# A change to a kernel

A Trainium2 kernel in raw Bass. Each change is traced through the code before it is run; then its result is given, and at the end why.

## The inputs

From the reference program:

~~~python
D_MODEL = 1024
BATCH = 1
SEQ = 128
DEPTH = 2
DEC_BATCH = 1
DEC_SEQ = 256
PAST_LEN = 128
GRID_W = 64
EPS = 1e-6
N_EVEN = (DEPTH + 1) // 2
N_ODD = DEPTH // 2
ML_HEADS = 4
ML_DK = 128
ML_DV = 128
ML_CHUNK = 64
MLA_HEADS = 8
MLA_Q_RANK = 384
MLA_KV_RANK = 256
MLA_NOPE = 64
MLA_ROPE = 32
MLA_V = 64
ATTN_BLOCK = 128
ROPE_BASE = 10000.0
SSD_HEADS = 8
SSD_P = 64
SSD_GROUPS = 2
SSD_N = 128
SSD_CHUNK = 64
GDN_HEADS = 4
GDN_DK = 128
GDN_DV = 128
GDN_CHUNK = 64
CONV_W = 5
MOE_GROUPS = 4
MOE_PER_GROUP = 8
MOE_EXPERTS = MOE_GROUPS * MOE_PER_GROUP
MOE_TOPK = 2
MOE_FF = 256
ML_W = ML_HEADS * ML_DK
MLA_OUT = MLA_HEADS * MLA_V
EVEN_SPLIT = [ML_W, ML_W, ML_HEADS * ML_DV, ML_HEADS * ML_DV, 2 * ML_HEADS, 2 * ML_HEADS,
              MLA_Q_RANK, MLA_KV_RANK, MLA_ROPE]
IN_EVEN = sum(EVEN_SPLIT)
OUT_EVEN = ML_HEADS * ML_DV + MLA_OUT
SSD_W = SSD_HEADS * SSD_P
SSD_BC = SSD_GROUPS * SSD_N
SSD_CONV_CH = SSD_W + 2 * SSD_BC
GDN_W = GDN_HEADS * GDN_DK
~~~

The reference program's inputs, by name, type and shape:

~~~text
x_prompt: float32 [1, 128, 1024]
x_sample: float32 [1, 256, 1024]
c: float32 [1, 1024]
cache_mla_kv: float32 [1, 1, 128, 256]
cache_mla_krope: float32 [1, 1, 128, 32]
state_mlstm_C: float32 [1, 1, 2, 4, 128, 128]
state_mlstm_n: float32 [1, 1, 2, 4, 128]
state_mlstm_m: float32 [1, 1, 2, 4]
state_ssd: float32 [1, 1, 2, 8, 64, 128]
state_gdn: float32 [1, 1, 2, 4, 128, 128]
c_ctx: float32 [1024]
ada_w: float32 [2, 1024, 6144]
ada_b: float32 [2, 6144]
norm_mix: float32 [2, 1024]
norm_ffn: float32 [2, 1024]
w_in_even: float32 [1, 1024, 2736]
ml_i_bias: float32 [1, 2, 4]
ml_f_bias: float32 [1, 2, 4]
ml_norm: float32 [1, 4, 128]
mla_q_norm: float32 [1, 384]
mla_w_uq: float32 [1, 384, 768]
mla_kv_norm: float32 [1, 256]
mla_w_ukv: float32 [1, 256, 1024]
w_out_even: float32 [1, 1024, 1024]
w_in_odd: float32 [1, 1024, 3616]
ssd_conv_w: float32 [1, 5, 1024]
ssd_conv_b: float32 [1, 1024]
ssd_dt_bias: float32 [1, 2, 8]
ssd_A_log: float32 [1, 2, 8]
ssd_D: float32 [1, 8]
ssd_norm: float32 [1, 512]
gdn_conv_w: float32 [1, 5, 1536]
gdn_conv_b: float32 [1, 1536]
gdn_dt_bias: float32 [1, 2, 4]
gdn_A_log: float32 [1, 2, 4]
gdn_norm: float32 [1, 128]
w_out_odd: float32 [1, 1024, 1024]
moe_w_group: float32 [2, 1024, 4]
moe_b_group: float32 [2, 4]
moe_w_expert: float32 [2, 1024, 32]
moe_b_expert: float32 [2, 32]
moe_w_gate: float32 [2, 32, 1024, 256]
moe_w_up: float32 [2, 32, 1024, 256]
moe_w_down: float32 [2, 32, 256, 1024]
norm_final: float32 [1024]
~~~

## The kernel

This version passes the check below. Parts that the changes do not touch are left out, as marked.

~~~python
from contextlib import ExitStack
import numpy as np
import concourse.bass as bass
from concourse import mybir
F32 = mybir.dt.float32
I32 = mybir.dt.int32
U32 = mybir.dt.uint32
ALU = mybir.AluOpType
ACT = mybir.ActivationFunctionType
AX = mybir.AxisListType.X
P = 128
D = 1024
KD = D // P
PROMPT, SAMPLE = 128, 256
T = PROMPT + SAMPLE
# ... lines 16 to 20 left out
Q_RANK, KV_RANK, NOPE, ROPE, MLA_H = 384, 256, 64, 32, 8
QK_DIM = NOPE + ROPE
# ... lines 23 to 32 left out
Z_S, XBC, DT, QKV, Z_G, GA = 0, 512, 1536, 1552, 3088, 3600
# ... lines 34 to 42 left out
HALF = EXPERTS // 2
DOUBLES = 2
AHEAD = 3
BUFFERS = 6
# ... lines 47 to 54 left out
BANKS = 8
RING = 3
SLOT = 4096
LANDING = RING
# ... lines 59 to 80 left out
FIRST_CONSTS = 2 * P
# ... lines 82 to 252 left out
def plan_weights():
# ... lines 254 to 257 left out
    items += [("even", n, last[n]) for n in (0, 1, 4, 2, 3, 5)]
# ... lines 259 to 261 left out
    items += [("odd", n, last[n]) for n in (3, 4, 7, 5, 1, 2, 0, 6)]
# ... lines 263 to 266 left out
def build(nc, a, o):
# ... lines 268 to 271 left out
    weight_at = {(w, what): n for n, (w, what, _) in enumerate(weights)}
    units = scan_units()
    es = ExitStack()
    with es:
        sems = {}
        def S(name):
            if name not in sems:
                sems[name] = es.enter_context(nc.semaphore(name))
            return sems[name]
        def sb(name, shape, dt=F32):
            return es.enter_context(nc.sbuf_tensor(name, shape, dt))
# ... lines 283 to 285 left out
        psum = es.enter_context(nc.psum_tensor("psum", [P, BANKS, 512], F32))
        full = [S(f"bank{b}_full") for b in range(BANKS)]
        free = [S(f"bank{b}_read") for b in range(BANKS)]
        def bank(*job):
            return psum[:, job_at[job] % BANKS, :]
        def computed(*job):
            n = job_at[job]
            return full[n % BANKS], n // BANKS + 1
        def taken(*job):
            n = job_at[job]
            return free[n % BANKS], n // BANKS + 1
# ... lines 297 to 336 left out
        ring = sb("ring", [P, RING, SLOT])
# ... lines 338 to 378 left out
        def carve(n, at=None):
            if at is None:
                at = used[0]
                used[0] += n
            assert at + n <= room, (at, n, room)
            used[1] = max(used[1], at + n)
            return arena[:, at:at + n]
# ... lines 386 to 389 left out
        ring_words = ring[:].rearrange("p r n -> p (r n)")
# ... lines 391 to 395 left out
        buffers[3] = (ring[:, 2, :].rearrange("p (w k f) -> p w k f", w=2, k=KD),
                      ring[:, 1, down_words:].rearrange("p (j d) -> p j d", j=2))
# ... lines 398 to 480 left out
        spin, sp, lg, cb, tot, ecb, etot, edif, ncb = (
            carve(72).rearrange("p (d c h) -> p d c h", d=2, c=TILES) for _ in range(9))
# ... lines 483 to 495 left out
        passing, lasting = (ring[:, 1, :], ring[:, 2, :]), (carve(4096), ring[:, 0, :])
# ... lines 497 to 508 left out
            return slice(BLOCK * h, BLOCK * h + BLOCK)
        def packed(ap):
            return ap[:, 0:4 * BLOCK]
        def on_diagonal(u):
            return heads(AT[u], 4)[:, :, 0:BLOCK]
        def crossing(u, h):
            at_ = P * h + BLOCK
            return AT[u][blocks[units[u][0]], at_:at_ + BLOCK]
        EB = [[passing[0][:, 512 * n:512 * n + 512] for n in two] for two in ((0, 1), (2, 3), (4, 0))]
        h0 = flat[:, TILES * 512:TILES * 512 + 1024].rearrange("p (d i n) -> p d i n", d=2, i=4)
        hflat = hT[:].rearrange("p k t -> p (k t)")
        gk = hflat[:, 0:1536].rearrange("p (c n) -> p c n", c=TILES)
        gv = hflat[:, 1536:3072].rearrange("p (c n) -> p c n", c=TILES)
        skip = flat[:, 0:TILES * 512].rearrange("p (c n) -> p c n", c=TILES)
        ysum = conv[:, 0:4, :].rearrange("p i t -> p (i t)")[:, 0:1536].rearrange("p (c n) -> p c n", c=TILES)
        ogsum = conv[:, 16:20, :].rearrange("p i t -> p (i t)")[:, 0:1536].rearrange("p (c n) -> p c n", c=TILES)
        def sm(at, n):
            return small[:, at:at + n]
        li = sm(0, 24).rearrange("p (d c h) -> p d c h", d=2, c=TILES)
        lf = sm(24, 24).rearrange("p (d c h) -> p d c h", d=2, c=TILES)
        tf = sm(48, 24).rearrange("p (d c h) -> p d c h", d=2, c=TILES)
        bcum = sm(72, 24).rearrange("p (d c h) -> p d c h", d=2, c=TILES)
        btot = sm(96, 24).rearrange("p (d c h) -> p d c h", d=2, c=TILES)
        rr = sm(120, 24).rearrange("p (d c h) -> p d c h", d=2, c=TILES)
        mst = sm(144, 16).rearrange("p (s d h) -> p s d h", s=2, d=2)
        emq, dec, wk, aexp, nmr = (sm(at_, 24).rearrange("p (q d h) -> p q d h", q=3, d=2) for at_ in (0, 24, 48, 160, 232))
        mx, mxa, den, den2 = (sm(at_, 8).rearrange("p (d h) -> p d h", d=2) for at_ in range(256, 288, 8))
        ms12 = sm(200, 12)
        ms3 = sm(212, 3)
        ms6 = sm(216, 3)
        nb, rs, rsi, nbm = (sm(at_, FLIGHT) for at_ in range(220, 232, FLIGHT))
        parts_at = mods_beside()
        block = es.enter_context(nc.Block())
        def every(eng):
            count = {}
            def done(ins, name):
                count[name] = count.get(name, 0) + 1
                ins.then_inc(S(name), 1)
                eng.wait_ge(S(name), count[name])
            def take(ins, *job):
                sem, n = taken(*job)
                ins.then_inc(sem, 1)
                eng.wait_ge(sem, n)
            return done, take
        def overflow_flag(eng, l):
            eng.wait_ge(S("flag"), l + 1)
            return eng.value_load(flag[0:1, l:l + 1], min_val=0, max_val=1)
        def overflow(eng, l):
            return eng.If(overflow_flag(eng, l))
        @block.sync
        def _(sp):
            sp.dma_start(cst[:, 0:FIRST_CONSTS], a["consts"][:, 0:FIRST_CONSTS]).then_inc(S("x_in"), 16)
            for c in range(TILES):
                src = a["x_prompt"][0] if c == 0 else a["x_sample"][0, (c - 1) * P:c * P, :]
                sp.dma_start(x_rows[:, c, :], src).then_inc(S("x_in"), 16)
            sp.dma_start(early[:], a["early"]).then_inc(S("early_in"), 16)
            ring_full = [S(f"ring{n}_full") for n in range(RING)]
            def load(n):
                kind, what, _ = weights[n]
                slot = landing if n == LANDING else ring[:, n % RING, :]
                arrived = S("landing_full") if n == LANDING else ring_full[n % RING]
                if (kind, what) == ("out", (1, 0)):
                    for u in (4, 5):
                        sp.wait_ge(*taken("Y1", u))
                if (kind, what) == ("out", (1, 1)):
                    for u in (4, 5):
                        sp.wait_ge(*computed("NU", u))
                if n > LANDING:
                    sp.wait_ge(*computed(*weights[n - RING][2]))
                if kind == "ada":
                    l, i, half = what
                    src = a["ada_w"][l].rearrange("(p k) n -> p k n", k=KD)[:, 4 * half:4 * half + 4, i * D:(i + 1) * D]
                    dst = slot.rearrange("p (k n) -> p k n", k=4)
                elif kind == "out":
                    l, half = what
                    w = a["w_out_even" if l == 0 else "w_out_odd"][0]
                    src = w.rearrange("(k p) n -> p k n", p=P)[:, :, 512 * half:512 * half + 512]
                    dst = slot.rearrange("p (k n) -> p k n", k=KD)
                elif kind == "even":
                    w = a["w_in_even"][0].rearrange("(p k) n -> p k n", k=KD)
# ... lines 589 to 594 stand in the diff
                    if what < 7:
                        n0, width = ODD_COLS[what]
                        src = w[:, :, n0:n0 + width]
                    else:
                        sp.dma_start(dst[:, :, 0:16], w[:, :, DT:DT + 16]).then_inc(ring_full[n % RING], 16)
                        src, dst = w[:, :, GA:GA + 16], dst[:, :, 16:32]
                sp.dma_start(dst, src).then_inc(arrived, 16)
            def expert_weights(l):
                return [a[n][l] for n in ("moe_w_gate", "moe_w_up", "moe_w_down")]
            kind_ = "gathered_"
            def gate_up_in(l, n, e, which=(0, 1)):
                if n >= BUFFERS:
                    sp.wait_ge(S(f"{kind_}gu_computed"), PAIRS * l + UNIT_OF[n - BUFFERS] + 1)
                arrived = S(f"{kind_}gu{n % BUFFERS}_in")
                for w in which:
                    src = expert_weights(l)[w][bass.ds(e, 1)].rearrange("e (p k) f -> p (e k) f", k=KD)
                    if n % BUFFERS != PATCHED:
                        sp.dma_start(buffers[n % BUFFERS][0][:, w], src).then_inc(arrived, 16)
                        continue
                    for k0, k1, at_ in patch_gu:
                        sp.dma_start(at_[:, w], src[:, k0:k1, :]).then_inc(arrived, 16)
            def down_in(l, n, e):
                if n >= BUFFERS:
                    sp.wait_ge(S(f"{kind_}y1_computed"), PAIRS * l + UNIT_OF[n - BUFFERS] + 1)
                arrived = S(f"{kind_}dn{n % BUFFERS}_in")
                src = expert_weights(l)[2][bass.ds(e, 1)].rearrange("e (p j) d -> p (e j) d", j=2)
                if n % BUFFERS != PATCHED:
                    sp.dma_start(buffers[n % BUFFERS][1], src).then_inc(arrived, 16)
                    return
                for j in range(2):
                    sp.dma_start(patch_down[j], src[:, j, :]).then_inc(arrived, 16)
            def fixed(n):
                return HALF * (n % 2) + n // 2
            def known(u):
                which = sorted(set(UNITS[u]))
                return [(n, fixed(n)) for n in which]
            def chosen(l, u):
                which = sorted(set(UNITS[u]))
                at = [n - 2 * AHEAD if u < AHEAD + DOUBLES else DOUBLES + HALF * (n % 2) + u - DOUBLES for n in which]
                return [(n, sp.value_load(expert_id[0:1, l, e:e + 1], min_val=0, max_val=EXPERTS - 1)) for n, e in zip(which, at)]
            def dense_experts(l):
                wg, wu, wd = expert_weights(l)
                kind = f"dense{l}_"
                def load_expert(e):
                    for w, m in ((0, wg), (1, wu)):
                        sp.dma_start(dense_gu[:, w], m[bass.ds(e, 1)].rearrange("e (p k) f -> p (e k) f", k=KD))\
                          .then_inc(S(f"{kind}gu_in"), 16)
                    return lambda: sp.dma_start(dense_dn, wd[bass.ds(e, 1)].rearrange("e (p j) d -> p (e j) d", j=2))\
                        .then_inc(S(f"{kind}dn_in"), 16)
                load_expert(0)()
                with sp.Fori(1, EXPERTS) as e:
                    sp.wait_ge(S(f"{kind}gu_computed"), e * 2)
                    down = load_expert(e)
                    sp.wait_ge(S(f"{kind}y_computed"), e * 6)
                    down()
            def moe(l):
                sp.wait_ge(*taken("mod", l, 3))
                with nc.allow_non_contiguous_dma(reason="one column per slice"):
                    for j in range(2):
                        sp.dma_start(shift_dram[l][j].rearrange("k p -> p k"), modT[:, l, 3, :, j]).then_inc(S("shift_out"), 16)
                if l == 0:
                    sp.wait_ge(*taken("pv", TILES - 1, MLA_H // 2 - 1))
                    sp.wait_ge(S("even_out"), 80)
                else:
                    sp.wait_ge(*computed("mT", 7))
                    sp.wait_ge(S("odd_out"), 64)
                sp.wait_ge(S("shift_out"), 32 * (l + 1))
                for j in range(2):
                    sp.dma_start(shift_rows[j], shift_dram[l][j].rearrange("k p -> (k p)").partition_broadcast(P))\
                        .then_inc(S("shift_in"), 16)
                for n, e in known(0):
                    gate_up_in(l, n, e)
                for n, e in known(0):
                    down_in(l, n, e)
                patched, in_wide = UNITS[2]
                gate_up_in(l, patched, fixed(patched))
                sooner, later = UNITS[1][::-1] if l == 0 else UNITS[1]
                gate_up_in(l, sooner, fixed(sooner))
                if l == 0:
                    sp.wait_ge(*computed("o", l, 3))
# ... lines 675 to 716 left out
                for c in range(TILES):
                    for w in range(2):
                        at = w * T + c * P
                        sp.dma_start(ysel[w][:, c], y_dram[l][at:at + P, :]).then_inc(S(f"chosen{c}_in"), 16)
            n_even = weight_at[("odd", 3)]
            for n in range(n_even):
                load(n)
                if n == 2 * MODS_FIRST:
                    sp.dma_start(cst[:, FIRST_CONSTS:], a["consts"][:, FIRST_CONSTS:]).then_inc(S("tables_in"), 16)
# ... lines 726 to 732 left out
        def _(pool):
            count = [0]
            def small_load(dst, src):
                pool.dma_start(dst, src).then_inc(S("small_in"), 16)
# ... lines 737 to 739 left out
            with nc.allow_non_contiguous_dma(reason="small vectors"):
# ... lines 741 to 790 left out
                        if n >= 2:
                            scatter(n - 2)
                    scatter(PAIRS - 2)
                pool.wait_ge(*taken("tb", 0))
                pool.dma_start(o["krope"][0, 0], tail[:, 0, KPE0:KPE0 + ROPE]).then_inc(S("even_out"), 16)
                for u in range(2):
                    for half in range(2):
                        pool.wait_ge(*taken("CU", u, half))
                for d in range(2):
                    pool.dma_start(o["C"][0, 0, d].rearrange("h k v -> k h v"),
                                   mlC[:, 0, d, :, 0:P]).then_inc(S("even_out"), 16)
                pool.dma_start(o["m"][0, 0].rearrange("d h -> (d h)").unsqueeze(0),
                               mst[0:1, 0, :, :].rearrange("p d h -> p (d h)")).then_inc(S("even_out"), 16)
                pool.wait_ge(S("even_norms"), 1)
                pool.dma_start(o["kv"][0, 0], ckn[:, 0, :]).then_inc(S("even_out"), 16)
                gathered(0)
                pool.wait_ge(*x_ready(2))
                pool.dma_start(gssd, along(a["ssd_norm"][0])).then_inc(S("odd_in"), 16)
                pool.dma_start(ggdn, along(a["gdn_norm"][0])).then_inc(S("odd_in"), 16)
                pool.wait_ge(S("l2_done"), 1)
                for d in range(2):
                    pool.dma_start(h0[:, d], a["state_ssd"][0, 0, d].rearrange("(i g) q n -> (g q) i n", g=2))\
                        .then_inc(S("odd_in"), 16)
                pool.wait_ge(S("conv_tile"), CONV_TILES)
                for d in range(2):
                    pool.dma_start(Sg[:, 1, d, :].rearrange("p (h v) -> p h v", h=4),
                                   a["state_gdn"][0, 0, d].rearrange("h k v -> k h v")).then_inc(S("gdn_in"), 16)
                pool.wait_ge(*taken("tx", TILES - 1))
                for c in range(TILES):
                    ins = nc.gpsimd.tensor_tensor(heads(skip[:, c, :], 8), heads(xN[:, c, :], 8),
                                                  bc(dskip[:], 2, [P, 8, SSD_P]), ALU.mult)
                ins.then_inc(S("skip"), 1)
                pool.wait_ge(S("odd_in"), 64)
                pool.wait_ge(*taken("zg", TILES - 1))
                gate = zg.rearrange("p c (h n) -> p (c h) n", h=4)
                nc.gpsimd.tensor_tensor(gate, gate, bc(ggdn, 1, [P, 12, P]), ALU.mult).then_inc(S("gate_gain"), 1)
                for d in range(2):
                    pool.dma_start(o["n"][0, 0, d].rearrange("h k -> k h"), n_out[:, d]).then_inc(S("even_out"), 16)
                for d in range(2):
                    pool.wait_ge(*taken("SU", d))
                    pool.dma_start(o["gdn"][0, 0, d].rearrange("h k v -> k h v"),
                                   Sg[:, 0, d, :].rearrange("p (h v) -> p h v", h=4)).then_inc(S("odd_out"), 16)
                    pool.wait_ge(*taken("hT", d))
                    pool.dma_start(o["ssd"][0, 0, d].rearrange("(i g) q n -> (g q) i n", g=2),
                                   hsO[:, d, :].rearrange("p (i n) -> p i n", i=4)).then_inc(S("odd_out"), 16)
                gathered(1)
                pool.wait_ge(S("gathered_turned"), turns(1, PAIRS - 2))
                pool.dma_start(final_row, along(a["norm_final"])).then_inc(S("final_gain_in"), 16)
                for c in range(TILES):
                    pool.wait_ge(S("y_rows"), 2 * (c + 1))
                    dst = o["yp"][0] if c == 0 else o["ys"][0, (c - 1) * P:c * P, :]
                    pool.dma_start(dst, mix[:].rearrange("p k t -> p (k t)")[:, c * D:(c + 1) * D]).then_inc(S("out"), 16)
                pool.wait_ge(S("odd_out"), 64)
                pool.wait_ge(S("out"), 16 * TILES)
                pool.wait_ge(S("even_out"), 112)
        SMALL = 16 * build.n_small
        @block.tensor
        def _(pe):
            at = [0]
            mm = nc.tensor.matmul
            def issue(*job):
                assert jobs[at[0]] == job, (jobs[at[0]], job)
                n = at[0]
                at[0] += 1
                if n >= BANKS:
                    pe.wait_ge(free[n % BANKS], n // BANKS)
                return psum[:, n % BANKS, :]
            def keep_busy(out, n):
                width = out.shape[-1]
                for _ in range(n):
                    mm(out, ident, cst[:, 0:width], start=True, stop=True)
            def ready(ins, *job):
                n = job_at[job] if job else at[0] - 1
                ins.then_inc(full[n % BANKS], 1)
            ring_count = [0] * RING
            ring_at = [0]
            def weight(kind, what):
                n = ring_at[0]
                assert weights[n][0:2] == (kind, what), (weights[n], kind, what)
                ring_at[0] += 1
                if n == LANDING:
# ... lines 872 to 879 stand in the diff
                for k in range(n):
                    if first_of == 0:
                        pe.wait_ge(S("h_even" if k % 2 == 0 else "h_odd"), k // 2 + 1)
                    elif first_of is not None:
                        pe.wait_ge(S("h"), k + 1)
                    ins = mm(out, lhs(k), rhs(k), start=(k == 0), stop=(k == n - 1))
                return ins
            def tok(c):
                return slice(c * P, (c + 1) * P)
            pe.wait_ge(S("x_in"), 16 * (TILES + 1))
            for k in range(KD):
                b = issue("xt", k)
                for c in range(TILES):
                    ins = nc.tensor.transpose(b[:, tok(c)], x_rows[:, c, k::KD], ident)
                ready(ins)
            def modulate(name, l, i):
                if name == "mod_rows":
                    b = issue(name, l, i)
                    for k in range(KD):
# ... lines 899 to 905 stand in the diff
                            ins = mm(b[at_:at_ + 32, 0:256], sil[:, k, :], w[:, k % 4, cols],
                                     start=(k == 0), stop=(k == KD - 1), tile_position=(0, at_))
                    ready(ins)
                else:
                    b = issue(name, l, i)
                    pe.wait_ge(*taken("mod_rows", l, i))
                    for r in range(2):
                        ins = nc.tensor.transpose(b[:, r * P:(r + 1) * P], mod_rows[:, r * P:(r + 1) * P], ident)
                    ready(ins)
            def beside(*job):
                for one in parts_at.get(job, []):
                    modulate(*one)
            def norm(n):
                b = issue("ss", n)
                for k in range(KD):
                    pe.wait_ge(S("squares"), KD * (n // 2) + k + 1)
                    if n == 0:
                        ins = mm(b[:, 0:T], ones, hT[:, k, :], start=(k == 0), stop=(k == KD - 1))
                        continue
                    for c in range(TILES):
                        ins = mm(b[:, c:c + 1], hT[:, k, tok(c)], ones[:, 0:1], start=(k + c == 0),
                                 stop=(k + c == KD + TILES - 2))
                ready(ins)
                if n:
                    b = issue("rs", n)
                    pe.wait_ge(S("token_scale"), 2)
                    for c in range(TILES):
                        ins = nc.tensor.transpose(b[:, tok(c)], rs_col[:, c:c + 1].to_broadcast([P, P]), ident)
                    ready(ins)
            norm(0)
            pe.wait_ge(S("silu_c"), 1)
            for l, i in MOD_PARTS[:MODS_FIRST]:
                modulate("mod_rows", l, i)
                modulate("mod", l, i)
            for n, name in ((0, "qT"), (1, "kT")):
# ... lines 941 to 946 stand in the diff
                for h in range(4):
                    ins = nc.tensor.transpose(b[:, tok(h)], col(h).to_broadcast([P, P]), ident)
                ready(ins)
            def four(b, lhs, rhs):
                for h in range(4):
                    ins = mm(b[:, tok(h)], lhs(h), rhs(h), start=True, stop=True)
                ready(ins)
            def two_heads(b, half, lhs, rhs):
                for n in range(2):
                    ins = mm(b[:, n * (P + 1):(n + 1) * (P + 1)], lhs(2 * half + n), rhs(2 * half + n), start=True, stop=True)
                ready(ins)
            def cumulate(n, lf_, tri, width):
                pe.wait_ge(S("log_decay"), n + 1)
                b = issue("cum", n)
                for d in range(2):
                    mm(b[:, d * width:(d + 1) * width], tri[d], lf_[:, d].rearrange("p c h -> p (c h)"),
                       start=True, stop=True)
                ready(mm(b[:, 2 * width:4 * width], ones, lf_.rearrange("p d c h -> p (d c h)"), start=True, stop=True))
            def even_rows(name, c, w, width=512):
                b = issue(name, c)
                ready(contract(b[:, 0:width], lambda k: hT[:, k, tok(c)], lambda k: w[:, k, 0:width], KD))
            def maxima(pair):
                pe.wait_ge(S("r"), 1)
                for u in (2 * pair, 2 * pair + 1):
                    d, c = units[u]
                    spread(issue("R", u), lambda h: rr[:, d, c, h:h + 1])
            def stabilisers(pair):
                pe.wait_ge(S("neg_m"), pair + 1)
                for u in (2 * pair, 2 * pair + 1):
                    d = units[u][0]
                    spread(issue("MR", u), lambda h: nmr[:, pair, d, h:h + 1])
            w = wview(weight("even", 4))
            for c in range(TILES):
                even_rows("ta", c, w)
            w = wview(weight("even", 2))
            even_rows("vN", 0, w)
            pe.wait_ge(S("small_in"), SMALL)
            pe.wait_ge(S("tables_in"), 16)
            b = issue("cols")
            ready(nc.tensor.transpose(b[:, 0:P], rows, ident))
            cumulate(0, lf, cum01, 12)
            even_rows("vN", 1, w)
            maxima(0)
            even_rows("vN", 2, w)
            stabilisers(0)
            maxima(1)
            pe.wait_ge(*taken("kT", 3))
            for c in range(TILES):
                b = issue("kN", c)
                for h in range(4):
                    ins = nc.tensor.transpose(b[:, tok(h)], kT[:, h, tok(c)], ident)
                ready(ins)
            w = wview(weight("even", 3))
            even_rows("oN", 0, w)
            stabilisers(1)
            maxima(2)
            even_rows("oN", 1, w)
            stabilisers(2)
            even_rows("oN", 2, w)
            w = wview(weight("even", 5))
            for c in range(TILES):
                even_rows("tb", c, w, IN_EVEN - 5 * 512)
            for pair in range(3):
                two = [(u, *units[u]) for u in (2 * pair, 2 * pair + 1)]
                sequence, moves_on = pair > 0, pair < 2
                for u, d, c in two[:1 + sequence]:
                    four(issue("SK", u), lambda h: kT[:, h, tok(c)], lambda h: qT[:, h, tok(c)])
                beside("N1", 2 * pair, 0)
                pe.wait_ge(*taken("vN", 2))
                for u, d, c in two:
                    for half in range(2):
                        b = issue("N1", u, half)
                        pe.wait_ge(*taken("SK", u if sequence else 0))
                        two_heads(b, half, lambda h: ST[d][:, tok(h)], lambda h: vN[:, c, h, :])
                if sequence:
                    for u, d, c in two:
                        for half in range(2):
                            b = issue("N2", u, half)
                            if pair == 1:
                                pe.wait_ge(S("n_start"), 1)
# ... lines 1027 to 1035 left out
            for n, src in enumerate((tail[:, 0], None, tail[:, 1], tail[:, 2])):
                src = kpin[:, 0:QK_DIM] if src is None else src[:, KPE0 - NOPE:KPE0 + ROPE]
                ins = nc.tensor.transpose(b[0:QK_DIM, tok(n)], src, ident)
# ... lines 1039 to 1046 left out
            for k in range(2):
                b = issue("kvT", k)
                for n, src in enumerate((ckn[:, 0], kvpast, ckn[:, 1], ckn[:, 2])):
                    ins = nc.tensor.transpose(b[:, tok(n)], src[:, tok(k)], ident)
# ... lines 1051 to 1133 left out
            def project_out(l):
# ... lines 1135 to 1157 left out
                for src, last in ((rB, False), (squares_ffn[(KD - 1) % 2], True)):
# ... lines 1159 to 1162 left out
                    for c in range(TILES):
                        ins = mm(b[:, c:c + 1], src[:, tok(c)], ones[:, 0:1], start=(not last and c == 0),
# ... lines 1165 to 1167 left out
            def ranks(l):
                b = issue("ct", l)
                keep_busy(b, 1)
# ... lines 1171 to 1180 left out
            def first_rows(l):
                for half in range(2):
                    b = issue("h0", l, half)
                    if half == 0:
                        keep_busy(b, 2)
# ... lines 1186 to 1207 left out
            def clear_banks(which):
                for n in range(at[0] - BANKS, at[0]):
                    if n % BANKS in which:
                        pe.wait_ge(free[n % BANKS], n // BANKS + 1)
            def gathered(l):
                kind = "gathered_"
                def turn(q):
# ... lines 1215 to 1217 left out
                    for k in range(KD):
                        ins = nc.tensor.transpose(psum[:, k // 4, tok(k % 4)], hrow[q % 2][:, tok(k)], ident)
                    ins.then_inc(S(f"{kind}turned"), 1)
                def gate_up(q):
# ... lines 1222 to 1230 left out
                    for k in range(KD):
                        for h in range(2):
                            half = slice(CAP * h, CAP * h + CAP)
                            ins = mm(psum[half, 2 + s, :].rearrange("p (w f) -> p w f", w=2), hg[s][:, k, half],
# ... lines 1235 to 1237 left out
                def turn_act(q):
# ... lines 1239 to 1241 left out
                    for j in range(2):
                        ins = nc.tensor.transpose(psum[:, 4, tok(j)], act_n[q % 2][:, j::2], ident)
                    ins.then_inc(S(f"{kind}act_turned"), 1)
                def down(q):
# ... lines 1246 to 1249 left out
                    for n, name in ((0, "ya"), (1, "yb")):
                        if q:
                            pe.wait_ge(S(kind + name), PAIRS * l + q)
                        for j in range(2):
                            for h in range(2):
                                half = slice(CAP * h, CAP * h + CAP)
                                ins = mm(psum[half, 5 + n, :], act_s[s][:, j, half],
# ... lines 1257 to 1274 left out
                keep_busy(psum[:, 7, :], 3)
# ... lines 1276 to 1280 left out
            def dense(l):
# ... lines 1282 to 1285 left out
                for c in range(TILES):
                    ins = mm(psum[:, 7, tok(c)], rs_col[:, c:c + 1].to_broadcast([P, P]), ident, start=True, stop=True)
                ins.then_inc(S(f"{kind}turned"), 1)
                pe.wait_ge(S(f"{kind}h"), 1)
                with pe.Fori(0, EXPERTS) as e:
                    pe.wait_ge(S(f"{kind}gu_in"), e * 32 + 32)
                    for j in range(2):
                        pe.wait_ge(S(f"{kind}act"), e * 2 + (j + 1))
                        for w in range(2):
                            ins = contract(psum[:, 2 * j + w, 0:T], lambda k: dense_gu[:, w, k, j::2],
# ... lines 1296 to 1299 left out
                    for q in range(6):
                        c, half = q // 2, q % 2
                        pe.wait_ge(S(f"{kind}y_taken"), e * 6 + (q + 1))
                        ins = contract(psum[:, 4 + q % 3, :], lambda j: actT[:, j, tok(c)],
# ... lines 1304 to 1306 left out
                for m in range(KD):
                    for c in range(TILES):
                        ins = nc.tensor.transpose(psum[:, m, tok(c)], yacc[:, c, m::KD], ident)
# ... lines 1310 to 1335 left out
            for n, i in enumerate(CONV_ORDER):
                if n == 8:
                    w = wview(weight("odd", 7))
# ... lines 1339 to 1356 left out
                if i % 4 == 0:
                    w = wview(weight("odd", 1 + i // 4))
                b = issue("xb", i)
                if n == 0:
                    keep_busy(b, 1)
# ... lines 1362 to 1375 left out
            def turned_blocks(b, src):
                in_blocks(b, src, lambda half, h: ident[half, half])
# ... lines 1378 to 1381 left out
            for name, n in (("zs", 0), ("zg", 6)):
                w = wview(weight("odd", n))
# ... lines 1384 to 1404 left out
            for pair in range(3):
# ... lines 1406 to 1409 left out
                def solve(b, u, d, c, half, after=False):
                    src = Rg[d] if sequence or after else gv[:, c, :]
                    for h in range(4):
                        ins = mm(b[half, tok(h)], XT[u][half, ofs(h)], src[half, tok(h)], start=True, stop=True,
# ... lines 1414 to 1522 left out
            for f in range(8):
                b = issue("mT", f)
                src = ysum if f < 4 else ogsum
                pe.wait_ge(S("odd_rows"), 1 if f < 4 else f - 2)
                for c in range(TILES):
                    ins = nc.tensor.transpose(b[:, tok(c)], src[:, c, tok(f % 4)], ident)
# ... lines 1529 to 1540 left out
            assert at[0] == len(jobs)
        @block.scalar
        def _(act):
# ... lines 1544 to 1704 left out
            def gathered(l):
                kind = "gathered_"
                def copy_turned(q):
# ... lines 1708 to 1710 left out
                    fn(hg[q % 2].rearrange("p (w k) s -> p w (k s)", w=2), psum[:, 0:2, :], ACT.Copy)\
# ... lines 1712 to 1715 left out
                def silu(q):
# ... lines 1717 to 1719 left out
                    fn(sgs, psum[:, 2 + q % 2, 0:FF], ACT.Silu).then_inc(S(f"{kind}silu"), 1)
                def first_columns(q):
# ... lines 1722 to 1726 left out
                    fn(yrow[q % 2][:, 0:512], psum[:, 5, :], ACT.Copy, scale=share[:, q:q + 1]).then_inc(S(f"{kind}ya"), 1)
# ... lines 1728 to 1738 left out
            def dense(l):
                with act.Fori(0, EXPERTS) as e:
                    for j in range(2):
                        act.wait_ge(S(f"dense{l}_gu_computed"), e * 2 + (j + 1))
                        fn(sg[:, j, :], psum[:, 2 * j, 0:T], ACT.Silu).then_inc(S(f"dense{l}_silu"), 1)
# ... lines 1744 to 1794 left out
            def gate_rows(name, dst, c):
                act.wait_ge(*computed(name, c))
                take(fn(dst[:, c, :], bank(name, c), ACT.Silu), name, c)
# ... lines 1798 to 1814 left out
            for c in range(TILES):
                for name, dst in (("tk", gk), ("tv", gv)):
                    act.wait_ge(*computed(name, c))
                    take(fn(dst[:, c, :], bank(name, c), ACT.Copy), name, c)
# ... lines 1819 to 1882 left out
        def _(dve):
# ... lines 1884 to 2010 left out
            for pair in range(3):
# ... lines 2012 to 2041 left out
                for u, d, c in two:
                    first = (d, c) in ((0, 0), (0, 1), (1, 2))
                    dst = hsum[:, c, :] if first else num[d]
                    if sequence:
                        o_(tt(heads(dst, 4), carried[d][:, :, 0:P], b4(den2[:, d]), ALU.mult))
                    else:
                        for half in range(2):
                            both = slice(2 * half, 2 * half + 2)
                            take(tt(heads(dst, 4)[:, both], two_of(bank("N1", u, half))[:, :, 0:P],
# ... lines 2051 to 2140 left out
            def router(l):
# ... lines 2142 to 2153 left out
                def first_max(dst, top, src, n, sc):
                    rk = rank[:, EXPERTS - n:EXPERTS]
                    o_(v.tensor_reduce(col(top), src, AX, ALU.max))
                    o_(tt(dst, src, col(top, n), ALU.is_equal))
                    o_(tt(dst, dst, bc(rk, 1, [P, TILES, n]), ALU.mult))
                    o_(v.tensor_reduce(col(sc), dst, AX, ALU.max))
                    o_(tt(dst, dst, col(sc, n), ALU.is_equal))
# ... lines 2161 to 2266 left out
            def gathered(l):
                kind = "gathered_"
                def act_products(q):
# ... lines 2270 to 2272 left out
                    tt(act_n[q % 2], sgs, psum[:, 2 + q % 2, FF:2 * FF], ALU.mult).then_inc(S(f"{kind}act"), 1)
                def copy_acts(q):
# ... lines 2275 to 2277 left out
                    v.tensor_copy(act_s[q % 2].rearrange("p j s -> p (j s)"), psum[:, 4, 0:2 * P])\
                        .then_inc(S(f"{kind}acts"), 1)
                def last_columns_of(q):
# ... lines 2281 to 2283 left out
                    ts(yrow[q % 2][:, 512:D], psum[:, 6, :], share[:, q:q + 1], None, ALU.mult).then_inc(S(f"{kind}yb"), 1)
# ... lines 2285 to 2302 left out
            def dense(l):
# ... lines 2304 to 2306 left out
                for k in range(KD):
                    for j, t0, t1 in SEGS:
                        done(stt(hT[:, k, t0:t1], xT[:, k, t0:t1], amp[:, l, 1, k, j:j + 1], psum[:, 7, t0:t1],
# ... lines 2310 to 2316 left out
                with dve.Fori(0, EXPERTS) as e:
                    for j in range(2):
                        dve.wait_ge(S(f"{kind}silu"), e * 2 + (j + 1))
                        tt(actT[:, j, :], sg[:, j, :], psum[:, 2 * j + 1, 0:T], ALU.mult)\
                            .then_inc(S(f"{kind}act"), 1)
                    for q in range(6):
                        c, half = q // 2, slice(q % 2 * 512, q % 2 * 512 + 512)
                        dve.wait_ge(S(f"{kind}y_computed"), e * 6 + (q + 1))
                        stt(yacc[:, c, half], psum[:, 4 + q % 3, :], comb[:, c, bass.ds(e, 1)],
# ... lines 2326 to 2328 left out
                for m in range(KD):
                    for j, t0, t1 in SEGS:
                        ins = stt(xT[:, m, t0:t1], psum[:, m, t0:t1], modT[:, l, 5, m, j:j + 1], xT[:, m, t0:t1],
# ... lines 2332 to 2370 left out
            for n, i in enumerate(CONV_ORDER):
                if n == 9:
                    dve.wait_ge(*taken("dg"))
                    for d in range(2):
                        for lo, n, src in ((0, 8, dg[:, :, 8 * d:8 * d + 8]), (8, 4, dg[:, :, 16 + 4 * d:20 + 4 * d])):
                            o_(tt(spin[:, d, :, lo:lo + n], src, bc(bias_o[:, d, lo:lo + n], 1, [P, TILES, n]), ALU.add))
# ... lines 2377 to 2442 left out
            for c in range(TILES):
                for name, dst, n in (("tx", xN, 512), ("tB", BN, 256)):
                    dve.wait_ge(*computed(name, c))
                    take(v.tensor_copy(dst[:, c, :], bank(name, c)[:, 0:n]), name, c)
# ... lines 2447 to 2450 left out
            for pair in range(3):
# ... lines 2452 to 2455 left out
                def carried_out(u, d, c):
                    og = ogsum[:, c, :]
                    dve.wait_ge(*computed("O2", u))
                    dst = og if first(d, c) else y2[d]
                    take(tt(heads(dst, 4), heads(bank("O2", u), 4), b4(ecb[:, d, c, 8:12]), ALU.mult), "O2", u)
# ... lines 2461 to 2578 left out
            for c in range(TILES):
                dve.wait_ge(S("final_roots"), c + 1)
                o_(v.reciprocal(rs_col[:, c:c + 1], rs_col[:, c:c + 1]))
                for half in range(2):
                    part = slice(4 * half, 4 * half + 4)
                    dst = mix[:].rearrange("p k t -> p (k t)")[:, c * D:(c + 1) * D]\
                        .rearrange("p (q k) -> p k q", k=KD)[:, part, :]
                    stt(dst, heads(bank("fin", c, half), 4), rs_col[:, c:c + 1], final_gain[:, part, :],
# ... lines 2587 to 2616 left out
~~~

## The check

Each version is built for the chip and then run in the instruction-level simulator with its race detector on. The run must end, and the outputs must be finite and agree with the reference within bounds. A version can fail by a data race, a semaphore race, a deadlock, NaN or inf, wrong values, a read of memory that it has not written, or a refusal by the build. The simulator fills memory that was never written with NaN and refuses most reads of bytes that still belong to an earlier tile. The race detector takes semaphore waits and drains, with what follows from them, as order. Queue order serves between TensorE's matmuls and transposes, except in the row-tile case below; on another engine it does not order a compute instruction's write after an earlier compute instruction's read, whatever the distance. It also counts as data races, when nothing orders them, two engines on one PSUM bank and 32-partition quadrant, reads included; two matmuls from different row tiles of one tiling mode into one bank and quadrant; and two Pool instructions in which different Q7 cores both read or both write the same 16 partitions, the cores being counted from each operand's start partition. A wait on an engine's compute instruction covers its earlier compute instructions. Most reads of SBUF or PSUM bytes last written under another tensor's name are refused, padding included.

## Change 1, to the kernel above

~~~diff
--- before.py
+++ after.py
@@ -589,6 +589,9 @@
                     n0, n1 = what * 512, min(what * 512 + 512, IN_EVEN)
                     src = w[:, :, n0:n1]
                     dst = slot.rearrange("p (k n) -> p k n", k=KD)[:, :, 0:n1 - n0]
+                    if what == 0:
+                        sp.dma_start(dst[:, :, 0:256], src[:, :, 0:256]).then_inc(S("first_columns_full"), 16)
+                        src, dst = src[:, :, 256:512], dst[:, :, 256:512]
                 else:
                     w = a["w_in_odd"][0].rearrange("(p k) n -> p k n", k=KD)
                     dst = slot.rearrange("p (k n) -> p k n", k=KD)
@@ -872,8 +875,14 @@
                     pe.wait_ge(S("landing_full"), 16)
                     return landing
                 ring_count[n % RING] += 32 if (kind, what) == ("odd", 7) else 16
+                if (kind, what) == ("even", 0):
+                    pe.wait_ge(S("first_columns_full"), 16)
+                else:
+                    pe.wait_ge(S(f"ring{n % RING}_full"), ring_count[n % RING])
+                return ring[:, n % RING, :]
+            def second_half(kind, what):
+                n = weight_at[(kind, what)]
                 pe.wait_ge(S(f"ring{n % RING}_full"), ring_count[n % RING])
-                return ring[:, n % RING, :]
             def wview(slot):
                 return slot.rearrange("p (k n) -> p k n", k=KD)
             def contract(out, lhs, rhs, n, first_of=None):
@@ -899,7 +908,7 @@
                         if k % 4 == 0:
                             if k and (l, i) == MOD_PARTS[MODS_FIRST - 1]:
                                 pe.wait_ge(free[at[0] % BANKS], at[0] // BANKS)
-                                keep_busy(psum[:, at[0] % BANKS, 0:FIRST_CONSTS], 5)
+                                keep_busy(psum[:, at[0] % BANKS, 0:FIRST_CONSTS], 10)
                             w = weight("ada", (l, i, k // 4)).rearrange("p (k n) -> p k n", k=4)
                         for quarter in range(4):
                             at_, cols = 32 * quarter, slice(256 * quarter, 256 * quarter + 256)
@@ -941,6 +950,10 @@
                 w = wview(weight("even", n))
                 for h in range(4):
                     b = issue(name, h)
+                    if (n, h) == (0, 0):
+                        keep_busy(b[:, 0:FIRST_CONSTS], 3)
+                    if (n, h) == (0, 2):
+                        second_half("even", 0)
                     ready(contract(b[:, 0:T], lambda k: w[:, k, h * P:(h + 1) * P], lambda k: hT[:, k, :], KD,
                                    first_of=0 if (n, h) == (0, 0) else None))
             def spread(b, col):
~~~

### Trace

1. The hunks, in order.
   - Hunk 1 (`load`): for kind "even" and `what == 0`, one load becomes two DMAs. Columns 0:256 of each k block go to a new semaphore `first_columns_full`. Columns 256:512 go to the slot's `ring{n}_full`.
   - Hunk 2 (`weight`): ("even", 0) waits for `first_columns_full` ≥ 16, and every other weight keeps its ring wait. A new `second_half` holds the ring wait.
   - Hunk 3 (`modulate`): the `keep_busy` count goes from 5 to 10, on the bank of the next job.
   - Hunk 4 (qT/kT loop): `keep_busy(b[:, 0:FIRST_CONSTS], 3)` is added before the first qT contraction, and `second_half("even", 0)` before h = 2.

2. Shapes of the two DMAs. `n0, n1` are 0 and min(512, IN_EVEN). EVEN_SPLIT begins with four widths of 512, so n1 = 512 and src is [128, 8, 512].
   `dst` is the 4096-word slot viewed as [128, 8, 512]. The first DMA moves [128, 8, 256] to columns 0:256 and the second moves [128, 8, 256] to 256:512. Together they cover 8 × 512 = 4096 words, the whole slot.
   Both sides have dim 0 = 128 and contiguous last runs of 1024 bytes. There are 8 runs per partition, far below the descriptor limit. The right-hand side of `src, dst = src[:, :, 256:512], dst[:, :, 256:512]` uses the old src and dst, so neither slice is taken from an already cut view.

3. Does the branch catch anything else? It sits inside `elif kind == "even"`. The odd loads have their own `else`, so ("odd", 0) is untouched. The closing `sp.dma_start(dst, src).then_inc(arrived, 16)` then issues the second half. The ring semaphore therefore still rises by exactly 16 for this load, the same 16 that `ring_count` adds.

4. Which slot, and might it be the landing buffer? In `weight` the test `n == LANDING` returns first, after waiting on `landing_full`. If ("even", 0) had index 3, the first-half wait would be skipped.
   The printed `if n == 2 * MODS_FIRST` in the loader, and the two `weight("ada", (l, i, k // 4))` calls per part, place 2·MODS_FIRST ada weights before the first even weight. That index is even, so it is not 3. `weights` itself is left out, but the PE's call order has to match it through its assert. With MODS_FIRST = 2, for instance, index 4 goes to ring slot 1, and `ring_count[1]` goes 16 → 32.

5. May the first-half DMA overwrite a slot still in use? In `load`, `sp.wait_ge(*computed(*weights[n - RING][2]))` stands before the kind branches, so both DMAs follow it. If n were at most LANDING the slot would be fresh. The write after the earlier reads is ordered for both halves.

6. Are all reads ordered after their writes? The qT loop by hand:
   - h = 0: `weight` has waited for `first_columns_full` ≥ 16, and the read is w[:, k, 0:128]. Covered.
   - h = 1: the read is 128:256. Covered.
   - h = 2: `second_half` waits on the ring semaphore before the contraction reads 256:384.
   - h = 3: the read is 384:512, later on the same queue, so the same wait covers it.

   The DMA page of the Trainium skill says only the full 16 means that all the data has landed. Each wait asks for a full 16 of one DMA, and the two halves in flight increment different semaphores. An early increment of one therefore cannot fill the other's count.

7. Is `ring_count[n % RING]` in `second_half` the right number? No `weight` call stands between `weight("even", 0)` and h = 2. The next is `weight("even", 1)` on the next trip of n, which is another ring slot. `weight_at[("even", 0)]` gives the same index n that `weight` took from `ring_at`, since both come from the same list. The value is the one the old wait used.

8. Can two different increments meet the ring wait? `ring{n}_full` first received 16 from the slot's earlier ada weight, and the PE waited for that before the job that frees the slot. The next 16 can come only from the second-half DMA. The load after that in this slot waits for `computed(...)` of this weight's last job. That job is left out as `last[n]`, but the reads of columns 384:512 come with qT 3, after `second_half`. `first_columns_full` has one incrementer and one wait.

9. PE reads of columns 0:256 while the second DMA still writes 256:512: do the bytes meet? In words per partition, h = 0, k = 1 reads 512:640, while the DMA writes 256:512 and 768:1024. At h = 1, k = 7 the read is 3712:3840 and the write 3840:4096. The patterns interleave but share no word.

10. Is there a new cycle? The SP issues both halves back to back after one wait and waits for nothing in between. The PE's new wait needs only the first half, and `second_half` the other; neither DMA depends on qT. The added `keep_busy` holds no wait. `h_even` and `h_odd` are waited for inside `contract`, as before.

11. `keep_busy(..., 10)`: `at[0]` is already past the mod_rows job, so the target is the next bank, not the one accumulating. `pe.wait_ge(free[at[0] % BANKS], at[0] // BANKS)` stands before it and frees that bank from its previous job's reader. Five more matmuls, each start and stop, write 256 fp32 words (1 KiB) of that 2 KiB bank. The next job's transposes overwrite what they use: `b[:, r * P:(r + 1) * P]` for r = 0, 1 covers all 256 columns.

12. `keep_busy(b[:, 0:256], 3)` on qT 0: `b` comes from `issue`, which waits for the bank's reader where n ≥ 8. The width is `out.shape[-1]` = 256, so the moving operand is cst[:, 0:256]. `FIRST_CONSTS = 2 * P` is exactly what the first DMA brought, and the PE waited for `x_in` ≥ 16·4 = 64, all four DMAs of that semaphore. `ident`'s definition is left out, but earlier PE transposes use it after that same wait.
   The real contraction then starts with `start=(k == 0)`, clearing the bank's bits and overwriting 0:384, so nothing from the dummy products stays in the result. They carry no increment, and the reader waits for `ready`, which is attached to the last real matmul. PE-to-PE order within the bank is queue order. Both are full-array matmuls on row 0, so no differing row tiles arise.

13. Names and resources. `S("first_columns_full")` is created at first use, like the other names, which costs one semaphore. The total cannot be formed from the printed lines. No SBUF is added. `second_half` is defined before its use, inside the same function.

14. Weighing. No fault was found. The riskiest new access is the qT h = 2 read of columns 256:384, which is closed by `second_half("even", 0)` with the unchanged ring count. Next is the overlapped but disjoint DMA write of step 9. The forecast is that the version passes.

Verdict before the run: it passes the check (chance of passing: 92 in 100).

### Result

The version passed the check. It also gave the right result on a Trainium2 chip.

## Why change 1 passed

A near version failed with a semaphore race:

~~~text
SemaphoreRace: PE (I-1822) waits for semaphore $119 ring1_full >= 32, which can be met by SP (I-62) (incremented it to 32) and also by SP (I-63) (incremented it to 48): on hardware the wait may pass after either.
~~~

From that version to this one:

~~~diff
--- before.py
+++ after.py
@@ -591,5 +591,5 @@
                     dst = slot.rearrange("p (k n) -> p k n", k=KD)[:, :, 0:n1 - n0]
                     if what == 0:
-                        sp.dma_start(dst[:, :, 0:256], src[:, :, 0:256]).then_inc(arrived, 16)
+                        sp.dma_start(dst[:, :, 0:256], src[:, :, 0:256]).then_inc(S("first_columns_full"), 16)
                         src, dst = src[:, :, 256:512], dst[:, :, 256:512]
                 else:
@@ -875,6 +875,9 @@
                     pe.wait_ge(S("landing_full"), 16)
                     return landing
-                ring_count[n % RING] += 32 if (kind, what) in (("odd", 7), ("even", 0)) else 16
-                pe.wait_ge(S(f"ring{n % RING}_full"), ring_count[n % RING] - (16 if (kind, what) == ("even", 0) else 0))
+                ring_count[n % RING] += 32 if (kind, what) == ("odd", 7) else 16
+                if (kind, what) == ("even", 0):
+                    pe.wait_ge(S("first_columns_full"), 16)
+                else:
+                    pe.wait_ge(S(f"ring{n % RING}_full"), ring_count[n % RING])
                 return ring[:, n % RING, :]
             def second_half(kind, what):
~~~

The easiest place to break was the count by which the PE learns that half a weight has landed. Two DMAs now fill one slot, and they run on engines that finish independently.

In the near version both halves incremented `arrived`, that is `ring1_full`. The first-half wait was `ring_count[n % RING] - 16`, which the message shows as `>= 32`. SP I-62 takes the semaphore to 32 and I-63 to 48. The message states the rule: the wait may pass after either. The DMA page of the Trainium skill gives the chip's reason: with two DMAs in flight on one semaphore, the later one's early engine completions can fill the earlier one's count, so columns 0:256 could be read stale.

Here `.then_inc(S("first_columns_full"), 16)` gives the first half its own semaphore, met by `pe.wait_ge(S("first_columns_full"), 16)`. `ring1_full` then gets one 16 for this load, and `ring_count` adds 16. `second_half("even", 0)` waits for it before h = 2 first reads columns from 256 on. Heads 0 and 1 read only 0:256.

The trace in hindsight. The forecast was right. Steps 6 and 8 decided it: separate semaphores, each wait asking for the full 16 of one DMA, and `second_half` ahead of columns 256:384. The message's `ring1_full` agrees with the slot 1 that step 4 gave as an example for MODS_FIRST = 2, and its 32 and 48 agree with step 4's starting count of 16, since in the near version each half added 16; in the passing version the count stops at step 4's 32.

Step 4's slot rested on left-out `weights`, step 8's release job on left-out `last[n]`, and step 12 on the unprinted definition of `ident`. Step 13's semaphore total could not be formed; the pass settles that the build accepted it, and that the added dummy matmuls broke nothing in this run.

To carry over. When one load is split into two DMAs so that a consumer can start on the first part, check that each part has its own semaphore, or that the second part's increment is ordered after the first's or after the wait for the first, and that the wait for the second part stands before the first read of its columns.
